# A change to a kernel

A Trainium2 kernel in raw Bass. Each change is traced through the code before it is run; then its result is given, and at the end why.

## The inputs

From the reference program:

~~~python
D_MODEL = 2048
BATCH = 1
SEQ = 256
DEPTH = 1
CHUNK = 64
D_PLE = 256
FOX_HEAD_DIM = 64
FOX_WIDTH = D_MODEL // 2
FOX_HEADS = FOX_WIDTH // FOX_HEAD_DIM
Q_BLOCK = 128
SSD_HEAD_DIM = 64
SSD_WIDTH = D_MODEL // 2
SSD_HEADS = SSD_WIDTH // SSD_HEAD_DIM
SSD_GROUPS = 2
SSD_STATE = 128
SSD_CONV = 4
SSD_CONV_DIM = SSD_WIDTH + 2 * SSD_GROUPS * SSD_STATE
MIX_WIDTH = FOX_WIDTH + SSD_WIDTH
IN_SPLITS = [
    FOX_WIDTH,
    FOX_WIDTH,
    FOX_WIDTH,
    FOX_HEADS,
    SSD_WIDTH,
    SSD_GROUPS * SSD_STATE,
    SSD_GROUPS * SSD_STATE,
    SSD_WIDTH,
    SSD_HEADS,
]
IN_COLS = int(sum(IN_SPLITS))
D_FF = 5632
FFN_CONV = 3
EPS = 1e-6
kernel_name = "hybrid_fox_ssd_convffn_ple"
_drawn_inputs = setup_inputs
def setup_inputs(seed: int = 0) -> dict:
    key = jax.random.key(seed)
    ks = jax.random.split(key, 24)
    f32 = jnp.float32
    def nrm(k, shape, scale):
        return jax.random.normal(k, shape, f32) * scale
    def gain(k, shape):
        return 1.0 + 0.05 * jax.random.normal(k, shape, f32)
    dt0 = jnp.exp(jax.random.uniform(ks[8], (DEPTH, SSD_HEADS), f32,
                                     np.log(1e-3).astype(np.float32), np.log(1e-1).astype(np.float32)))
    dt_bias = dt0 + jnp.log(-jnp.expm1(-dt0))
    return {
        "x": jax.random.normal(ks[0], (BATCH, SEQ, D_MODEL), f32),
        "p": jax.random.normal(ks[1], (DEPTH, BATCH, SEQ, D_PLE), f32),
        "mix_norm_w": gain(ks[2], (DEPTH, D_MODEL)),
        "w_in": nrm(ks[3], (DEPTH, D_MODEL, IN_COLS), D_MODEL ** -0.5),
        "fox_forget_bias": jax.random.uniform(ks[4], (DEPTH, FOX_HEADS), f32, 1.0, 4.0),
        "ssd_conv_w": nrm(ks[5], (DEPTH, SSD_CONV, SSD_CONV_DIM), SSD_CONV ** -0.5),
        "ssd_conv_b": nrm(ks[6], (DEPTH, SSD_CONV_DIM), 0.02),
        "ssd_dt_bias": dt_bias,
        "ssd_A_log": jnp.log(jax.random.uniform(ks[7], (DEPTH, SSD_HEADS), f32, 1.0, 16.0)),
        "ssd_D": gain(ks[9], (DEPTH, SSD_HEADS)),
        "ssd_norm_w": gain(ks[10], (DEPTH, SSD_WIDTH)),
        "w_out": nrm(ks[11], (DEPTH, MIX_WIDTH, D_MODEL), MIX_WIDTH ** -0.5),
        "ffn_norm_w": gain(ks[12], (DEPTH, D_MODEL)),
        "w_gate_up": nrm(ks[13], (DEPTH, D_MODEL, 2 * D_FF), D_MODEL ** -0.5),
        "ffn_conv_w": nrm(ks[14], (DEPTH, FFN_CONV, D_FF), FFN_CONV ** -0.5),
        "ffn_conv_b": nrm(ks[15], (DEPTH, D_FF), 0.02),
        "w_down": nrm(ks[16], (DEPTH, D_FF, D_MODEL), D_FF ** -0.5),
        "ple_norm_w": gain(ks[17], (DEPTH, D_MODEL)),
        "w_ple_gate": nrm(ks[18], (DEPTH, D_MODEL, D_MODEL), D_MODEL ** -0.5),
        "w_ple_proj": nrm(ks[19], (DEPTH, D_PLE, D_MODEL), D_PLE ** -0.5),
        "final_norm_w": gain(ks[20], (D_MODEL,)),
    }
def setup_inputs(seed=0):
    import zlib
    import numpy as np
    out = dict(_drawn_inputs(seed))
    spreads = {}
    factors = {'ssd_conv_b': 3.428, 'ffn_conv_b': 6.964, 'ple_norm_w': 8.0}
    for name, (base, spread) in spreads.items():
        noise = np.random.default_rng([zlib.crc32(name.encode()), seed]).standard_normal(out[name].shape)
        drawn = base * np.exp(spread * noise) if base else spread * noise
        out[name] = __import__('jax').numpy.asarray(drawn.astype(out[name].dtype))
    for name, factor in factors.items():
        out[name] = (out[name] * factor).astype(out[name].dtype)
    return out
~~~

## The kernel

This version passes the check below. Parts that the changes do not touch are left out, as marked.

~~~python
from contextlib import ExitStack
import concourse.bass as bass
from concourse import mybir
F32 = mybir.dt.float32
F32R = mybir.dt.float32r
BF16 = mybir.dt.bfloat16
ALU = mybir.AluOpType
ACT = mybir.ActivationFunctionType
AX_X = mybir.AxisListType.X
P = 128
EPS = 1e-6
MASKED = -1e30
RING = 4
CHUNK = 1024
COLS = 512
MT = COLS // P
BLK = 32
# ... lines 18 to 21 left out
def build(nc, x, p, mix_norm_w, w_in, fox_forget_bias, ssd_conv_w, ssd_conv_b, ssd_dt_bias, ssd_A_log,
          ssd_D, ssd_norm_w, w_out, ffn_norm_w, w_gate_up, ffn_conv_w, ffn_conv_b, w_down, ple_norm_w,
          w_ple_gate, w_ple_proj, final_norm_w, out):
    _, T, D = x.shape
    TT = T // P
    KD = D // P
    DP = p.shape[3]
    H = fox_forget_bias.shape[1]
    W = ssd_norm_w.shape[1]
    HD = W // H
    WT = W // P
# ... lines 33 to 54 left out
    SET_A, SET_B, SET_C, SET_D = (2, 3), (4, 5), (0, 1), (6, 7)
# ... lines 56 to 62 left out
    OUT_SETS, DOWN_SETS = (SET_B, SET_A, SET_C, SET_D), (SET_C, SET_A, SET_B, SET_D)
# ... lines 64 to 87 left out
    with ctx:
        def sb(name, shape, dt=F32):
            return ctx.enter_context(nc.sbuf_tensor(name, shape, dt))
        def sem(name):
            return ctx.enter_context(nc.semaphore(name))
# ... lines 93 to 114 left out
        def at(name, shape, dt=F32, offset=None):
            size = 4 if dt != BF16 else 2
            for n in shape[1:]:
                size *= n
            offset = top[0] if offset is None else offset
            top[0] = max(top[0], (offset + size + 31) // 32 * 32)
            assert arena + top[0] <= nc.sbuf_usable_end, (name, arena + top[0], nc.sbuf_usable_end)
            return nc.alloc_sbuf_tensor_at(name, shape, dt, offset=arena + offset)
        K1 = 1024
# ... lines 124 to 131 stand in the diff
        xdt = at("xdt", [P, TT, W], offset=32 * K1)
        xdt_parts = at("xdt_parts", [P, TT, H, 2 * HD], F32R, offset=40 * K1)
        zT = blocked("zT", 32 * K1)
        y_foxT = at("y_foxT", [P, WT, T], offset=32 * K1)
        xsT = at("xsT", [P, WT, T], offset=64 * K1)
        bcT = at("bcT", [P, 2 * G, T], offset=72 * K1)
        cbT = at("cbT", [P, G, 3 * P], offset=76 * K1)
        conv_out = at("conv_out", [P, 2, 2, T])
        early_spare = at("early_spare", [P, COLS])
        group_cols = at("group_cols", [P, TT * NB, MT, BLK], offset=top[0])
        top[0] -= 4 * COLS * TT
        prob = at("prob", [P, 2, 3 * P])
        mT = at("mT", [P, 2, 3 * P])
        y_squares = conv_out, at("y_squares", [P, 2, 2, T], offset=top[0] - 8 * 3 * P * 2)
        y_root = at("y_root", [P, T], offset=top[0] - 2 * 4 * T)
# ... lines 147 to 155 stand in the diff
        dt_tok = at("dt_tok", [P, TT, 2 * H])
        cum_tok = at("cum_tok", [P, TT, 2 * H])
        d_all, d_pairs = at("d_all", [P, H]), at("d_pairs", [P, WT])
# ... lines 159 to 198 left out
        ps = ctx.enter_context(nc.psum_tensor("ps", [P, 8, 512], F32))
# ... lines 200 to 211 left out
        gain_landed, gain_turned, gain_copied = sem("gain_landed"), sem("gain_turned"), sem("gain_copied")
# ... lines 213 to 216 left out
        pool_step, consts_made, masks_made = sem("pool_step"), sem("consts_made"), sem("masks_made")
        par_turned, par_copied, p_turned, p_hi_made, p_lo_made = map(
            sem, ("par_turned", "par_copied", "p_turned", "p_hi_made", "p_lo_made"))
        x_turned, x_new = sem("x_turned"), sem("x_new")
        blocks_made, blocks_out, cols_landed = sem("blocks_made"), sem("blocks_out"), sem("cols_landed")
        h_hi_made, h_lo_made = sem("h_hi_made"), sem("h_lo_made")
        x_squared, x_summed, root_made, rms_col_made, rms_q_made = map(
            sem, ("x_squared", "x_summed", "root_made", "rms_col_made", "rms_q_made"))
        group_left, group_turned, group_out, group_landed, conv_first = map(
            sem, ("group_left", "group_turned", "group_out", "group_landed", "conv_first"))
        conv_step, silu_made = sem("conv_step"), sem("silu_made")
        xs_turned, xdt_made, xdt_hi_made, xdt_lo_made = map(sem, ("xs_turned", "xdt_made", "xdt_hi_made", "xdt_lo_made"))
        cb_ready, cb_copied = sem("cb_ready"), sem("cb_copied")
        wfd_hi_made, wfd_lo_made, fd_ready, fd_step, fd_abs, fd_exp, a_exp = map(
            sem, ("wfd_hi_made", "wfd_lo_made", "fd_ready", "fd_step", "fd_abs", "fd_exp", "a_exp"))
        fd_copied, fd_turned, falls_made, falls_turned, cum_made, cum_turned = map(
            sem, ("fd_copied", "fd_turned", "falls_made", "falls_turned", "cum_made", "cum_turned"))
# ... lines 234 to 240 stand in the diff
            sem, ("s_ready", "max_made", "prob_made", "inv_made", "prob_normed", "prob_turned", "prob_hi_made", "prob_lo_made"))
        o_ready, y_part_made, y_made = map(sem, ("o_ready", "y_part_made", "y_made"))
        decay_made, m_made, m_hi_made, m_lo_made, yo_ready, yo_part_made, y_summed, ys_made = map(
            sem, ("decay_made", "m_made", "m_hi_made", "m_lo_made", "yo_ready", "yo_part_made", "y_summed", "ys_made"))
        z_squared = sem("z_squared")
        z_made, gated, y_squared, y_sums_made, y_root_made, y_rms_made, y_normed = map(
            sem, ("z_made", "gated", "y_squared", "y_sums_made", "y_root_made", "y_rms_made", "y_normed"))
        mix_hi_made, mix_lo_made = sem("mix_hi_made"), sem("mix_lo_made")
        ffn_step, ffn_silu, ffn_act, ffn_hi, gate_out_free = map(
            sem, ("ffn_step", "ffn_silu", "ffn_act", "ffn_hi", "gate_out_free"))
        unit_left, unit_turned, unit_out, unit_landed = map(
            sem, ("unit_left", "unit_turned", "unit_out", "unit_landed"))
# ... lines 253 to 259 left out
        def load_chunk(sp, n, src, q=0):
# ... lines 261 to 263 left out
        def load_unit_chunk(sp, n, src, q=0):
# ... lines 265 to 284 left out
        def make_lo(dve, n, q=0):
            dve.wait_ge(w_hi_made, n + RING * q + 1)
            hi, lo = parts(n)
# ... lines 288 to 290 left out
        def multiply_by_pass(pe, n, kks, banks, last, hi_made, lo_made, turn=None):
            def one_pass(parts_, h_part):
                for kk in kks:
                    for t in range(TT):
                        k = 2 * n + kk
                        mm = pe.matmul(ps[:, banks[t], :], h_part[:, k, t * P:(t + 1) * P],
# ... lines 297 to 309 left out
        UNIT_BANKS = (SET_C, SET_A)
# ... lines 311 to 330 left out
        group_landings = lambda name: (group_landed, 16 * sum(
            NB * (MT if n[0] == "q" else 1) for n in turned_names[:turned_names.index(name) + 1]))
        def group_from_dram(sp, name):
# ... lines 334 to 337 left out
            if name[0] == "z":
                sp.wait_ge(mix_lo_made, WT // 4 * (int(name[1]) + 1))
            by_quarter = group_dram.rearrange("t (i k) (j c) -> j k (t i) c", k=BLK, j=NB)
            for j in range(NB):
                rows_ = slice(j * BLK, (j + 1) * BLK)
# ... lines 343 to 357 stand in the diff
            return ps[:, bank, k % 2 * T:(k % 2 + 1) * T], k // 2 + 1
        def carried_before(norm, i):
            return NDN * (norm - 1) + i
        def carried_x(norm, k):
            return turned_cols[norm - 1][:, :, k % MT, :], 64 * (carried_before(norm, k // MT) + 1)
        by_block = lambda tile: tile.rearrange("p (a q) -> p a q", q=BLK)
# ... lines 364 to 369 left out
        def carry_back(sp, norm, i):
# ... lines 371 to 375 left out
            for j in range(NB):
                rows_ = slice(j * BLK, (j + 1) * BLK)
                sp.dma_start(turned_cols[norm - 1][rows_, :, :, :].rearrange("p a m q -> p a (m q)"),
                             by_quarter[j]).then_inc(cols_landed, 16)
        def multiply_group(pe, n, g, c, only=(0, 1), a0=0, a1=COLS):
# ... lines 381 to 384 left out
            for i, (kk, t) in enumerate(order):
                if t not in only:
                    continue
                hi, lo = (w[:, kk * COLS + a0:kk * COLS + a1] for w in parts(n))
                dst = ps[:, (g.banks if a0 == 0 else SET_D)[t], a0:a1]
# ... lines 390 to 392 left out
                mm = pe.matmul(dst, b, hi, start=False, stop=last and kk == 1)
# ... lines 394 to 399 left out
        evacuated = {n: (group_left, TT * (i + 1)) for i, n in enumerate(turned_names)}
# ... lines 401 to 407 left out
        def wait_banks(pe, name, banks):
            waits = {}
            for b in banks:
# ... lines 411 to 413 left out
                bank_user[b] = evacuated[name]
            for s, val in waits.values():
                pe.wait_ge(s, val)
# ... lines 417 to 422 stand in the diff
        e0 = end["bc"]
        pe_after, act_after, dve_after, sp_before = {}, {}, {}, {}
        def after(table, n, what, *args):
            table.setdefault(n, []).append((what, args))
        def plan():
            def all_after(n, name, *args):
                after(pe_after, n, name, *args)
                after(act_after, n + LEAD, name, *args)
# ... lines 431 to 459 left out
            after(dve_after, e0 + 6 + LEAD, "softplus")
            after(pe_after, e0 + 8, "turn_falls")
            after(dve_after, e0 + 8 + LEAD, "cumulate")
            all_after(e0 + 10, "cums")
            after(dve_after, e0 + 11 + LEAD, "make_row", 0)
            after(dve_after, e0 + 12 + LEAD, "make_row", 1)
            all_after(e0 + 14, "cb", 0)
# ... lines 467 to 472 stand in the diff
            a0 = end["v0"]
            fox_at = lambda i: a0 + i
            for i in range(H + 3):
                after(pe_after, fox_at(i), "fox", i)
                after(act_after, fox_at(i) + LEAD, "fox", i)
                after(dve_after, fox_at(i) + LEAD - 1, "fox", i)
            for b in range(WT // 2):
# ... lines 480 to 507 left out
        SIG_AT, MUL_AT, ADD_AT, SQUARE_AT, GAIN_AT = (GROUP - 1 + LEAD + j for j in (0, 1, 4, 5, 6))
        def run(table, n, steps):
            for name, args in table.get(n, ()):
                if name in steps:
                    steps[name](*args)
        def flush(table, n, steps):
# ... lines 514 to 524 stand in the diff
            x_v = x[0].rearrange("(t p) n -> p t n", p=P)
            for j, (a, b) in enumerate(X_PIECES):
                cols = slice(2 * a * P, 2 * b * P)
# ... lines 528 to 543 left out
            row = 0
# ... lines 545 to 555 left out
            steps = dict(carry_out=lambda i: carry_out(sp, 1, i), carry_back=lambda i: carry_back(sp, 1, i),
# ... lines 557 to 621 left out
        def _(pool):
            steps = [0]
# ... lines 624 to 643 left out
            select(sel_f[:, :], sel_f[:, :], ALU.not_equal, 1.0, -2 * H, 1, -1, 2 * H).then_inc(masks_made, 1)
            select(scan_keep[:, P:P + 1], scan_keep[:, P:P + 1], ALU.is_ge, 0.0, H - 1, -1, 0, 1).then_inc(masks_made, 1)
            for a in (0, T):
# ... lines 647 to 675 stand in the diff
            pool.wait_ge(silu_made, 2 * len(conv_names))
            for h in range(H):
                if h >= ROWS_AHEAD:
# ... lines 679 to 684 stand in the diff
                linked()
                link(pool.tensor_tensor(first[:, 0, :], first[:, 0, :], first[:, 1, :], ALU.add))
                linked()
            total, term = (tile[:, 0, 0, :] for tile in y_squares)
            pool.tensor_tensor(total, total, term, ALU.add).then_inc(y_squared, 1)
        @block.tensor
        def _(pe):
# ... lines 692 to 699 left out
            def turn_x(b):
# ... lines 701 to 705 left out
                for kk in range(2):
                    for t in range(TT):
                        k = 2 * b + kk
                        mm = pe.transpose(ps[:, X_BANKS[b % len(X_BANKS)], kk * T + t * P:kk * T + t * P + P],
# ... lines 710 to 725 left out
            def turn_par():
                pe.wait_ge(par_landed, 16 * 12)
                pe.wait_ge(h_lo_made, KD)
                for i, r in enumerate(par_spans):
                    mm = pe.transpose(ps[:, 1, i * P:i * P + r], par_rows[0:r, i, :], ident[0:r, 0:r])
                mm.then_inc(par_turned, 1)
            def turn_p():
                pe.wait_ge(p_landed, 16)
                pe.wait_ge(h_lo_made, KD)
                for kk in range(2):
                    for t in range(TT):
                        mm = pe.transpose(ps[:, 0, kk * T + t * P:kk * T + t * P + P],
                                          ptok[:, t, kk * P:(kk + 1) * P], ident[:, :])
                mm.then_inc(p_turned, 1)
            def fd():
                pe.wait_ge(wfd_lo_made, 1)
                for k in range(KD):
                    pe.matmul(ps[0:4 * H, TURN_BANK, 0:T], w_fd_parts[:, k, :], hHi[:, k, :],
                              start=k == 0, stop=False, skip_group_check=True)
                    mm = pe.matmul(ps[0:2 * H, TURN_BANK, 0:T], w_fd_parts[:, k, 0:2 * H], hLo[:, k, :],
                                   start=False, stop=k == KD - 1, skip_group_check=True)
                mm.then_inc(fd_ready, 1)
            def turn_fd():
                pe.wait_ge(fd_copied, 1)
                for t in range(TT):
                    mm = pe.matmul(ps[:, SPARE_BANK, t * 2 * H:(t + 1) * 2 * H], fd_raw[:, t * P:(t + 1) * P], sel_f[0:4 * H, :],
                                   start=True, stop=True, skip_group_check=True)
                mm.then_inc(fd_turned, 1)
            def turn_falls():
                pe.wait_ge(falls_made, 1)
                for t in range(TT):
                    mm = pe.transpose(ps[0:2 * H, SPARE_BANK, T + t * P:T + (t + 1) * P], fdt[:, 5, t, :], ident[:, :])
                mm.then_inc(falls_turned, 1)
            def cums():
                pe.wait_ge(cum_made, 1)
                for t in range(TT):
                    mm = pe.transpose(ps[:, SPARE_BANK, P + t * 2 * H:P + (t + 1) * 2 * H],
                                      cum[:, t * P:(t + 1) * P], ident[0:2 * H, 0:2 * H])
                mm.then_inc(cum_turned, 1)
            def cb(g):
# ... lines 766 to 770 left out
                for s, l0, width, dst in ((0, 0, T, 0), (1, P, P, T)):
                    mm = pe.matmul(ps[:, SPARE_BANK, dst:dst + width], bcT[:, g, s * P:(s + 1) * P],
                                   bcT[:, G + g, l0:l0 + width], start=True, stop=True, skip_group_check=True)
                mm.then_inc(cb_ready, 1)
            STATE_ORDER = ((probT_hi, 2 * HD, 1), (probT_lo, HD, 1), (probT_lo, HD, 0), (probT_hi, 2 * HD, 0))
            VALUE_ORDER = ((probT_hi, 2 * HD, 0), (probT_hi, 2 * HD, 1), (probT_lo, HD, 1), (probT_lo, HD, 0))
            def fox(i):
                if 2 <= i < H + 2:
                    h = i - 2
                    pe.wait_ge(prob_normed, 2 * h + 2)
                    if h >= 1:
                        pe.wait_ge(prob_lo_made, h)
# ... lines 783 to 820 stand in the diff
                    if h == 0:
                        pe.wait_ge(xdt_lo_made, 2 * TT)
                    if h >= 3:
                        pe.wait_ge(y_summed, h - 2)
                    pe.wait_ge(m_lo_made, h + 1)
                    for n, (m, width, t) in enumerate(STATE_ORDER):
                        a, b, dst = ((0, T, 0), (T, 3 * P, P))[t]
                        mm = pe.matmul(ps[0:width, s_bank(h), dst:T], xdt_parts[:, t, h, 0:width], m[:, h % 2, a:b],
                                       start=n == 0, stop=n in (1, 3), skip_group_check=True)
                    mm.then_inc(yo_ready, 1)
            def turn_xs(half):
# ... lines 832 to 838 left out
                for t in range(TT):
                    for j in range(WT // 2):
                        mm = pe.transpose(ps[:, XS_BANKS[TT * half + t], j * P:(j + 1) * P],
# ... lines 842 to 847 left out
            steps = dict(turn_par=turn_par, turn_p=turn_p, fd=fd, turn_fd=turn_fd, turn_falls=turn_falls, cums=cums, cb=cb, fox=fox,
                         ssd=ssd, turn_xs=turn_xs, gate_norm=gate_norm)
# ... lines 850 to 934 left out
        def _(act):
            def copy(dst, src, scale=1.0):
                return act.activation(dst, src, ACT.Copy, scale=scale)
# ... lines 938 to 971 left out
            def leave_z(b):
# ... lines 973 to 975 left out
            def leave_group(g):
# ... lines 977 to 984 left out
            def conv_first_tap(u):
# ... lines 986 to 993 left out
            def turn_xs(half):
# ... lines 995 to 999 left out
            def p_hi():
                act.wait_ge(p_turned, 1)
                copy(pHi[:, :, :], ps[:, 0, :]).then_inc(p_hi_made, 1)
            def square_x(t):
                for j in range(len(X_PIECES)):
                    act.wait_ge(x_landed[j], 16)
                if t > 0:
                    act.wait_ge(x_squared, t)
                act.activation(x_squares[:, :], xtok[:, t, :], ACT.Square, accum_out=x_sum[:, 0, t:t + 1]).then_inc(x_squared, 1)
            def fd():
# ... lines 1010 to 1015 left out
            def fox(i):
                if 2 <= i < H + 2:
# ... lines 1018 to 1031 stand in the diff
                    if h >= 2:
                        act.wait_ge(prob_turned, h - 1)
# ... lines 1034 to 1039 stand in the diff
                    act.wait_ge(m_made, h + 1)
                    if h >= 2:
                        act.wait_ge(yo_ready, h - 1)
                    copy(mT_hi[:, h % 2, :], mT[:, h % 2, :]).then_inc(m_hi_made, 1)
                if i >= 2:
# ... lines 1045 to 1048 left out
                    copy(y_part[:, h % 2, :], ps[HD:2 * HD, s_bank(h), 0:T]).then_inc(yo_part_made, 1)
                if i < H:
# ... lines 1051 to 1056 left out
                    row = ssd_spread[:, h % ROWS_AHEAD, :]
# ... lines 1058 to 1065 left out
            def square_z(half):
# ... lines 1067 to 1069 left out
            def gate_norm():
                act.wait_ge(y_sums_made, 1)
                act.activation(y_root[:, :], ps[:, SPARE_BANK, 0:T], ACT.Sqrt, bias=eps[:, :], scale=1.0 / W).then_inc(y_root_made, 1)
            def split_ssd(b):
                act.wait_ge(y_normed, 2 * b + 2)
                copy(mixHi[:, WT + 2 * b:WT + 2 * b + 2, :], xsT[:, 2 * b:2 * b + 2, :]).then_inc(mix_hi_made, 1)
            def leave_out(i):
                square_columns(1, i)
            def turn_out(i):
                for k in range(MT * i, MT * (i + 1)):
                    make_h(1, k, par_ffn)
            def leave_down(g):
                square_columns(2, g)
# ... lines 1083 to 1089 stand in the diff
            copy(root[:, 0:1], eps[:, :]).then_inc(tables_loaded, 1)
            act.wait_ge(gain_copied, 1)
            for n in range(len(front)):
# ... lines 1093 to 1095 left out
                if n == 0:
                    act.wait_ge(first_landed, 16)
                    copy(w_hi[:, 0, 0:COLS], w_raw[:, 0, 0:COLS]).then_inc(first_hi_made, 1)
                    act.wait_ge(w_landed[0], 16)
                    copy(w_hi[:, 0, COLS:CHUNK], w_raw[:, 0, COLS:CHUNK]).then_inc(w_hi_made, 1)
# ... lines 1101 to 1119 left out
            def ffn_unit_hi(u):
                act.wait_ge(ffn_act, u + 1)
                dst = actHi[:, 2 * u:2 * u + 2, :] if isinstance(u, int) else actHi[:, bass.ds(u * 2, 2), :]
# ... lines 1123 to 1241 left out
        def _(dve):
# ... lines 1243 to 1286 left out
            def leave_group(g):
# ... lines 1288 to 1295 left out
            def p_lo():
# ... lines 1297 to 1304 left out
            def fd():
                dve.wait_ge(fd_ready, 1)
                dve.tensor_copy(fd_raw[:, :], ps[0:4 * H, TURN_BANK, 0:T]).then_inc(fd_copied, 1)
            def logits():
# ... lines 1309 to 1316 left out
            def softplus():
# ... lines 1318 to 1325 left out
                link(dve.scalar_tensor_tensor(by_tok(1), by_tok(1), 1.0, by_tok(3), ALU.add, ALU.mult))
                link(dve.tensor_scalar(by_tok(4), by_tok(0), 0.0, None, ALU.max))
                dve.scalar_tensor_tensor(dt_tok[:, :, :], by_tok(1), 2.0, by_tok(4), ALU.mult, ALU.add).then_inc(dt_copied, 1)
                dve.wait_ge(dt_copied, 1)
                dve.wait_ge(a_exp, 1)
                dve.wait_ge(consts_made, 4)
                dve.scalar_tensor_tensor(by_tok(5), dt_tok[:, :, :], -1.0, a_tok[:, :].unsqueeze(1).to_broadcast([P, TT, 2 * H]),
# ... lines 1333 to 1339 stand in the diff
            def make_row(attention):
                c = cum[:, :]
                if not attention:
                    by_pair = d_all[:, :].rearrange("p (k e) -> p k e", e=2)
                    for e in range(2):
                        half = slice(e * HD, (e + 1) * HD)
                        ins = dve.tensor_copy(d_pairs[half, :], by_pair[half, :, e])
                    ins.then_inc(d_paired, 1)
                    dve.wait_ge(d_paired, 1)
                    dve.tensor_copy(ssd_rows[:, 0:P], c[:, 0:P]).then_inc(ssd_rows_made, 1)
# ... lines 1350 to 1356 stand in the diff
                dve.tensor_copy(cum_tok[:, :, :], turned).then_inc(dt_copied, 1)
            def cb(g):
                dve.wait_ge(cb_ready, g + 1)
                dve.wait_ge(masks_made, 6)
                dve.tensor_tensor(cbT[:, g, :], ps[:, SPARE_BANK, 0:3 * P], causal[:, :], ALU.mult).then_inc(cb_copied, 1)
            def leave_v(g):
                half = int(g.name[1])
                heads = slice(half * H // 2, (half + 1) * H // 2)
                for t in range(TT):
                    dve.wait_ge(v_hi_made, TT * half + t + 1)
                    dve.scalar_tensor_tensor(v_parts[:, t, heads, HD:2 * HD], ps[:, g.banks[t], :].rearrange("p (h d) -> p h d", d=HD),
                                             rms_col[:, t:t + 1], v_parts[:, t, heads, 0:HD],
                                             ALU.mult, ALU.subtract).then_inc(v_lo_made, 1)
# ... lines 1370 to 1382 stand in the diff
                    dve.wait_ge(prob_made, 2 * h + 2)
                    dve.reciprocal(row_inv[:, h, :], row_sum[:, h, :]).then_inc(inv_made, 1)
                    dve.wait_ge(inv_made, h + 1)
                    for t, (a, b) in enumerate(((0, P), (P, 3 * P))):
                        dve.tensor_scalar(prob[:, h % 2, a:b], prob[:, h % 2, a:b], row_inv[:, h, t:t + 1], None,
                                          ALU.mult).then_inc(prob_normed, 1)
                if 2 <= i < H + 2:
                    h = i - 2
# ... lines 1391 to 1402 stand in the diff
                    dve.wait_ge(m_hi_made, h + 1)
                    dve.tensor_tensor(mT_lo[:, h % 2, :], mT[:, h % 2, :], mT_hi[:, h % 2, :], ALU.subtract).then_inc(m_lo_made, 1)
                if i >= 2:
                    h = i - 2
                    rows_ = slice((h % 2) * HD, (h % 2 + 1) * HD)
# ... lines 1408 to 1410 left out
                    dve.tensor_tensor(y_sum[rows_, :], ps[0:HD, s_bank(h), 0:T], y_part[:, h % 2, :], ALU.add).then_inc(y_summed, 1)
                if i < H:
                    h = i
                    dve.wait_ge(decay_made, h + 1)
# ... lines 1415 to 1422 left out
            def turn_xs(half):
                heads = slice(half * H // 2, (half + 1) * H // 2)
                h0 = H + half * (H // 2)
                by_head = lambda t: t.rearrange("p (h d) -> p h d", d=HD)
# ... lines 1427 to 1472 left out
            def turn_down(g):
                for k in range(MT * g, MT * (g + 1)):
                    make_h(2, k, par_ple)
            def turn_par():
                dve.wait_ge(par_turned, 1)
# ... lines 1478 to 1484 stand in the diff
                         scale_ssd=scale_ssd, split_ssd=split_ssd,
                         leave_out=leave_out, turn_out=turn_out)
            dve.memset(idle_in[:, :], 0.0).then_inc(idle_in_made, 1)
            dve.wait_ge(gain_turned, 1)
# ... lines 1489 to 1673 left out
def kernel(**inputs):
# ... lines 1675 to 1679 left out
    for name in _INS:
        a = np.ascontiguousarray(inputs[name])
        arrays[f"in_{name}"] = a
        args.append(nc.dram_tensor(f"in_{name}", a.shape, mybir.dt.from_np(a.dtype), kind="ExternalInput").ap())
# ... lines 1684 to 1687 left out
~~~

## The check

Each version is built for the chip and then run in the instruction-level simulator with its race detector on. The run must end, and the outputs must be finite and agree with the reference within bounds. A version can fail by a data race, a semaphore race, a deadlock, NaN or inf, wrong values, a read of memory that it has not written, or a refusal by the build. The simulator fills memory that was never written with NaN and refuses most reads of bytes that still belong to an earlier tile.

## Change 1, to the kernel above

~~~diff
--- before.py
+++ after.py
@@ -124,8 +124,9 @@
         ROWS_AHEAD = 4
         NB = P // BLK
         blocked = lambda name, offset: at(name, [P, 2, TT * NB, MT, BLK], offset=offset)
-        qE, qO = (at(n, [P, WT, T], offset=a * K1) for n, a in (("qE", 0), ("qO", 56)))
-        kE, kO = (blocked(n, a * K1) for n, a in (("kE", 8), ("kO", 16)))
+        q_hi, q_lo = (at(n, [P, WT, T], F32R, offset=a * K1) for n, a in (("q_hi", 0), ("q_lo", 56)))
+        k_hi, k_lo = (at(n, [P, 2, TT * NB, MT, BLK], F32R, offset=a * K1) for n, a in (("k_hi", 8), ("k_lo", 16)))
+        q_raw, k_raw = at("q_raw", [P, WT, T], offset=56 * K1), blocked("k_raw", 16 * K1)
         probT_hi, probT_lo = (at(f"probT_{n}", [P, 2, 3 * P], F32R, offset=(24 + 3 * i) * K1) for i, n in enumerate(("hi", "lo")))
         y_part = at("y_part", [HD, 2, T], offset=30 * K1)
         v_parts = at("v_parts", [P, TT, H, 2 * HD], F32R, offset=40 * K1)
@@ -147,9 +148,9 @@
         decay, mT_hi, mT_lo = prob, probT_hi, probT_lo
         w_fd = at("w_fd", [P, KD, 2 * H], offset=24 * K1)
         w_fd_parts = at("w_fd_parts", [P, KD, 4 * H], F32R, offset=26 * K1)
-        ssd_rows, fox_rows = at("ssd_rows", [2 * H, 3 * P]), at("fox_rows", [2 * H, T])
+        ssd_rows, fox_rows = at("ssd_rows", [2 * H, 3 * P]), at("fox_rows", [2 * H, 3 * P])
         ssd_rows_dram = nc.dram_tensor("ssd_rows_dram", [H, 3 * P], F32)
-        fox_rows_dram = nc.dram_tensor("fox_rows_dram", [H, T], F32)
+        fox_rows_dram = nc.dram_tensor("fox_rows_dram", [H, 3 * P], F32)
         ssd_spread = at("ssd_spread", [P, ROWS_AHEAD, 3 * P], offset=79 * K1)
         sel_f = at("sel_f", [P, 2 * H])
         mask, causal = at("mask", [P, 3 * P]), at("causal", [P, 3 * P], offset=30 * K1 + 512)
@@ -234,7 +235,7 @@
         fox_rows_made, dt_copied = sem("fox_rows_made"), sem("dt_copied")
         d_paired = sem("d_paired")
         ssd_rows_made, ssd_rows_out, falls_bounded = sem("ssd_rows_made"), sem("ssd_rows_out"), sem("falls_bounded")
-        q_filled, fox_rows_out, fox_rows_landed = sem("q_filled"), sem("fox_rows_out"), sem("fox_rows_landed")
+        qk_hi_made, qk_lo_made, fox_rows_out, fox_mask_made = map(sem, ("qk_hi_made", "qk_lo_made", "fox_rows_out", "fox_mask_made"))
         spread_landed = [sem(f"spread_landed{s}") for s in range(ROWS_AHEAD)]
         v_hi_made, v_lo_made = sem("v_hi_made"), sem("v_lo_made")
         s_ready, max_made, prob_made, inv_made, prob_normed, prob_turned, prob_hi_made, prob_lo_made = map(
@@ -343,15 +344,18 @@
                 if name in conv_names:
                     dst = group_cols[rows_, :, :, :]
                 else:
-                    dst = {"z": (zT, zT), "k": (kE, kO)}[name[0]][j // 2][rows_, int(name[1]), :, :, :]
+                    dst = {"z": zT, "k": k_raw}[name[0]][rows_, int(name[1]), :, :, :]
                 sp.dma_start(dst.rearrange("p a m q -> p a (m q)"), by_quarter[j]).then_inc(group_landed, 16)
         def queries_from_dram(sp, name, ms):
             if ms[0] == 0:
                 sp.wait_ge(group_out, 16 * TT * (turned_names.index(name) + 1))
+                sp.wait_ge(p_turned, 1)
+                sp.wait_ge(par_turned, 1)
+                sp.wait_ge(gain_turned, 1)
             by_tile = group_dram.rearrange("t (i k) (j m q) -> j m k (t i) q", k=BLK, j=NB, m=MT)
             for j in range(NB):
                 for m in ms:
-                    dst = (qE, qO)[j // 2][j * BLK:(j + 1) * BLK, MT * int(name[1]) + m, :]
+                    dst = q_raw[j * BLK:(j + 1) * BLK, MT * int(name[1]) + m, :]
                     sp.dma_start(by_block(dst), by_tile[j, m]).then_inc(group_landed, 16)
         def turned_x(k):
             bank = X_BANKS[(k // 2) % len(X_BANKS)]
@@ -417,6 +421,7 @@
         LEAD = 3
         CARRY_OUT, CARRY_BACK, H_AFTER = LEAD + 5, LEAD + 7, LEAD + 7
         LAST_OUT, LAST_BACK, LAST_H = LEAD + 5, LEAD + 6, LEAD + 5
+        SPLIT_K, SPLIT_Q = LEAD + 6 + 3, LEAD + 6 + 5
         assert LAST_H == KU
         GROUP_OUT, GROUP_BACK, GROUP_READY, Z0_LATER = LEAD + 5, LEAD + 6, LEAD + 6, 3
         end = {g.name: done[g.name] for g in in_groups + out_groups}
@@ -467,6 +472,9 @@
             all_after(e0 + 16, "cb", 1)
             all_after(end["x0"] + 13, "turn_xs", 0)
             all_after(end["x1"] + 13, "turn_xs", 1)
+            for name, ready in (("k0", SPLIT_K), ("q0", SPLIT_Q), ("k1", SPLIT_K), ("q1", SPLIT_Q)):
+                after(act_after, end[name] + ready, "split_qk", name)
+                after(dve_after, end[name] + ready, "split_qk", name)
             b0 = end["x1"] + 17
             for i in range(H + 2):
                 all_after(b0 + i * 5 // 4, "ssd", i)
@@ -514,11 +522,17 @@
             for m in sorted(k for k in table if k >= n):
                 run(table, m, steps)
         S_BANKS = (0, 1, 7)
-        TURN_BANK, SPARE_BANK = 6, 7
+        TURN_BANK, SPARE_BANK, VALUE_BANK = 6, 7, 7
         X_BANKS = (0, 1, 6, 7)
         XS_BANKS = (0, 1, 6, 7)
         groups = {g.name: g for g in in_groups + out_groups}
         s_bank = lambda h: S_BANKS[h % 3]
+        qk_names = ("k0", "q0", "k1", "q1")
+        def qk_tiles(name):
+            half = int(name[1])
+            if name[0] == "k":
+                return [tile[:, half, :, :, :].rearrange("p a m q -> p (a m q)") for tile in (k_raw, k_hi, k_lo)]
+            return [tile[:, MT * half:MT * (half + 1), :].rearrange("p m t -> p (m t)") for tile in (q_raw, q_hi, q_lo)]
         @block.sync
         def _(sp):
             as_rows = lambda a: a.rearrange("(r p) -> r p", p=P)
@@ -647,29 +661,12 @@
                 select(mask[:, a:a + P], mask[:, a:a + P], ALU.is_ge, MASKED, 0, 1, -1, P).then_inc(masks_made, 1)
             for a in (0, T):
                 select(causal[:, a:a + P], causal[:, a:a + P], ALU.is_ge, 0.0, 0, -1, 1, P).then_inc(masks_made, 1)
-            pool.wait_ge(masks_made, 6)
-            whole_rows = lambda tile, a, n: tile[a:a + n, :, :, :, :].rearrange("p h a m q -> p (h a m q)")
-            for i, half in enumerate((whole_rows(kE, P // 2, P // 2), whole_rows(kO, 0, P // 2))):
-                pool.memset(half, 0.0).then_inc(masks_made, 1)
-                pool.wait_ge(masks_made, 7 + i)
             with nc.allow_non_contiguous_dma(reason="the forget and dt columns of w_in are 16 wide"):
                 pool.wait_ge(w_lo_made, 3)
                 pool.dma_start(w_fd[:, :, 0:H], win_v[:, :, c_f:c_f + H]).then_inc(fd_landed, 16)
                 pool.dma_start(w_fd[:, :, H:2 * H], win_v[:, :, c_dt:c_dt + H]).then_inc(fd_landed, 16)
-            pool.wait_ge(x_squared, TT)
-            pool.wait_ge(p_turned, 1)
-            pool.wait_ge(par_turned, 1)
-            for i, (q, a) in enumerate(((qE, P // 2), (qO, 0))):
-                pool.memset(q[a:a + P // 2, :, :], 0.0).then_inc(q_filled, 1)
-                pool.wait_ge(q_filled, 2 * i + 1)
-                pool.memset(q[a:a + 1, :, :], 1.0).then_inc(q_filled, 1)
-            pool.wait_ge(fox_rows_made, 1)
+            pool.wait_ge(fox_rows_made, 2)
             pool.dma_start(fox_rows_dram[:, :], fox_rows[0:H, :]).then_inc(fox_rows_out, 16)
-            pool.wait_ge(fox_rows_out, 16)
-            by_head = fox_rows_dram.rearrange("(h m e) (a q) -> e h a m q", e=2, m=MT, q=BLK)
-            for e, (keys, row) in enumerate(((kE, P // 2), (kO, 0))):
-                for half in range(2):
-                    pool.dma_start(keys[row:row + 1, half, :, :, :], by_head[e:e + 1, half, :, :, :]).then_inc(fox_rows_landed, 16)
             pool.wait_ge(ssd_rows_made, 3)
             pool.dma_start(ssd_rows_dram[:, :], ssd_rows[H:2 * H, :]).then_inc(ssd_rows_out, 16)
             pool.wait_ge(ssd_rows_out, 16)
@@ -679,6 +676,22 @@
                     pool.wait_ge(decay_made, h - ROWS_AHEAD + 1)
                 pool.dma_start(ssd_spread[:, h % ROWS_AHEAD, :], ssd_rows_dram[h:h + 1, :].to_broadcast([P, 3 * P])
                                ).then_inc(spread_landed[h % ROWS_AHEAD], 16)
+            pool.wait_ge(fox_rows_out, 16)
+            pool.wait_ge(masks_made, 6)
+            for i in range(H + 2):
+                if i < H:
+                    h = i
+                    if h < ROWS_AHEAD:
+                        pool.wait_ge(decay_made, H - ROWS_AHEAD + h + 1)
+                    else:
+                        pool.wait_ge(max_made, 2 * (h - ROWS_AHEAD) + 2)
+                    pool.dma_start(ssd_spread[:, h % ROWS_AHEAD, :], fox_rows_dram[h:h + 1, :].to_broadcast([P, 3 * P])
+                                   ).then_inc(spread_landed[h % ROWS_AHEAD], 16)
+                if i >= 2:
+                    h = i - 2
+                    pool.wait_ge(spread_landed[h % ROWS_AHEAD], 16 * (H // ROWS_AHEAD + h // ROWS_AHEAD + 1))
+                    row = ssd_spread[:, h % ROWS_AHEAD, :]
+                    pool.tensor_tensor(row, row, mask[:, :], ALU.add).then_inc(fox_mask_made, 1)
             for half, (first, second) in enumerate((tile[:, 0, :, :], tile[:, 1, :, :]) for tile in y_squares):
                 pool.wait_ge(z_squared, half + 1)
                 link(pool.tensor_tensor(first, first, second, ALU.add))
@@ -783,38 +796,37 @@
                     for b in range(3):
                         mm = pe.transpose(ps[:, TURN_BANK, b * P:(b + 1) * P], prob[:, h % 2, b * P:(b + 1) * P], ident[:, :])
                     mm.then_inc(prob_turned, 1)
-                if i >= 3:
-                    h = i - 3
-                    pe.wait_ge(prob_lo_made, h + 1)
+                if i >= 4 and i % 2 == 0:
+                    h0 = i - 4
+                    pe.wait_ge(prob_lo_made, h0 + 2)
+                    if h0 % (H // 2) == 0:
+                        pe.wait_ge(*evacuated[f"v{h0 // (H // 2)}"])
+                    if h0 >= 2:
+                        pe.wait_ge(y_made, h0)
+                    for e in range(2):
+                        for n, (probs, width, t) in enumerate(VALUE_ORDER):
+                            a, b, dst = ((0, T, 0), (T, 3 * P, P))[t]
+                            mm = pe.matmul(ps[0:width, VALUE_BANK, e * T + dst:(e + 1) * T], v_parts[:, t, h0 + e, 0:width], probs[:, e, a:b],
+                                           start=n == 0, stop=n >= 2, skip_group_check=True)
+                    mm.then_inc(o_ready, 1)
+                if i < H and i % 2 == 0:
+                    h = i
+                    half, m = h // 2 // MT, h // 2 % MT
                     if h % (H // 2) == 0:
-                        pe.wait_ge(*evacuated[f"v{h // (H // 2)}"])
-                    if h < H - 1:
-                        pe.wait_ge(prob_made, 2 * h + 4)
-                    for n, (probs, width, t) in enumerate(VALUE_ORDER):
-                        a, b, dst = ((0, T, 0), (T, 3 * P, P))[t]
-                        mm = pe.matmul(ps[0:width, s_bank(h + 1), dst:T], v_parts[:, t, h, 0:width], probs[:, h % 2, a:b],
-                                       start=n == 0, stop=n >= 2, skip_group_check=True)
-                    mm.then_inc(o_ready, 1)
-                if i < H:
-                    h = i
-                    bank = s_bank(h)
-                    if h % (H // 2) == 0:
-                        pe.wait_ge(*group_landings(("q0", "q1")[h // (H // 2)]))
+                        pe.wait_ge(qk_lo_made, 2 * half + 2)
                     if h == 0:
                         pe.wait_ge(y_summed, H)
-                        pe.wait_ge(q_filled, 4)
-                        pe.wait_ge(fox_rows_landed, 64)
-                    if h == 3:
-                        pe.wait_ge(prob_made, 2)
-                    if h >= 4:
-                        pe.wait_ge(y_made, h - 3)
-                    half, m = h // 2 // MT, h // 2 % MT
-                    queries, keys = (qE, qO)[h % 2][:, h // 2, :], (kE, kO)[h % 2][:, half, :, m, :]
-                    scores = by_block(ps[:, bank, 0:3 * P])
-                    pe.matmul(scores[:, 0:NB, :], queries[:, 0:P], keys[:, 0:NB, :],
-                              start=True, stop=False, skip_group_check=True)
-                    pe.matmul(scores[:, NB:3 * NB, :], queries[:, P:T], keys[:, :, :],
-                              start=False, stop=True, skip_group_check=True).then_inc(s_ready, 1)
+                    else:
+                        pe.wait_ge(max_made, 2 * h)
+                    passes = ((q_hi, k_hi), (q_hi, k_lo), (q_lo, k_hi))
+                    for n, (queries, keys) in enumerate(passes):
+                        for t, (a, b, blocks) in enumerate(((0, NB, NB), (NB, 3 * NB, 2 * NB))):
+                            for e in range(2):
+                                rows_ = slice(e * HD, (e + 1) * HD)
+                                mm = pe.matmul(by_block(ps[:, e, 0:3 * P])[:, a:b, :], queries[rows_, h // 2, t * P:(t + 1) * P],
+                                               keys[rows_, half, 0:blocks, m, :], start=n == 0 and t == 0, stop=n == len(passes) - 1,
+                                               skip_group_check=True)
+                    mm.then_inc(s_ready, 1)
             def ssd(i):
                 if i >= 2:
                     h = i - 2
@@ -1018,14 +1030,14 @@
                     h = i - 2
                     act.wait_ge(prob_turned, h + 1)
                     if h >= 2:
-                        act.wait_ge(o_ready, h - 1)
+                        act.wait_ge(o_ready, h // 2)
                     copy(probT_hi[:, h % 2, :], ps[:, TURN_BANK, 0:3 * P]).then_inc(prob_hi_made, 1)
-                if i >= 3:
-                    h = i - 3
-                    act.wait_ge(o_ready, h + 1)
-                    if h >= 2:
-                        act.wait_ge(y_made, h - 1)
-                    copy(y_part[:, h % 2, :], ps[HD:2 * HD, s_bank(h + 1), 0:T]).then_inc(y_part_made, 1)
+                if i >= 4 and i % 2 == 0:
+                    h0 = i - 4
+                    act.wait_ge(o_ready, h0 // 2 + 1)
+                    if h0 >= 2:
+                        act.wait_ge(y_made, h0)
+                    copy(y_part[:, :, :].rearrange("p e t -> p (e t)"), ps[HD:2 * HD, VALUE_BANK, :]).then_inc(y_part_made, 1)
                 if i < H:
                     h = i
                     act.wait_ge(max_made, 2 * h + 2)
@@ -1034,6 +1046,12 @@
                     for t, (a, b) in enumerate(((0, P), (P, 3 * P))):
                         act.activation(prob[:, h % 2, a:b], prob[:, h % 2, a:b], ACT.Exp, scale=-1.0,
                                        bias=neg_max[:, h, t:t + 1], accum_out=row_sum[:, h, t:t + 1]).then_inc(prob_made, 1)
+            def split_qk(name):
+                raw, hi, _ = qk_tiles(name)
+                act.wait_ge(*group_landings(name))
+                if name == "q0":
+                    act.wait_ge(x_squared, TT)
+                copy(hi, raw).then_inc(qk_hi_made, 1)
             def ssd(i):
                 if 1 <= i < H + 1:
                     h = i - 1
@@ -1083,7 +1101,7 @@
             def turn_down(g):
                 for k in range(MT * g, MT * (g + 1)):
                     make_h(2, k, par_ple)
-            steps = dict(leave_group=leave_group, conv_first=conv_first_tap, leave_v=leave_v, leave_z=leave_z, square_z=square_z, turn_p=p_hi, fd=fd, fox=fox, ssd=ssd, turn_xs=turn_xs,
+            steps = dict(split_qk=split_qk, leave_group=leave_group, conv_first=conv_first_tap, leave_v=leave_v, leave_z=leave_z, square_z=square_z, turn_p=p_hi, fd=fd, fox=fox, ssd=ssd, turn_xs=turn_xs,
                          conv_silu=conv_silu, split_fox=split_fox, gate_norm=gate_norm, split_ssd=split_ssd, leave_out=leave_out, turn_out=turn_out)
             act.dma_start(mix_rows[:, :], mix_norm_w[0].rearrange("(r p) -> r p", p=P)).then_inc(gain_landed, 16)
             act.wait_ge(consts_made, 4)
@@ -1333,7 +1351,7 @@
                                          ALU.mult, ALU.mult).then_inc(falls_made, 1)
             def cumulate():
                 dve.wait_ge(falls_turned, 1)
-                dve.wait_ge(masks_made, 8)
+                dve.wait_ge(masks_made, 2)
                 dve.tensor_tensor_scan(cum[:, :], scan_keep[:, :], ps[0:2 * H, SPARE_BANK, T:2 * T], 0.0,
                                        ALU.mult, ALU.add).then_inc(cum_made, 1)
                 dve.wait_ge(cum_made, 1)
@@ -1350,7 +1368,8 @@
                     dve.tensor_scalar(ssd_rows[:, P:T], c[:, P:T], c[:, P - 1:P], None, ALU.add).then_inc(ssd_rows_made, 1)
                     dve.tensor_copy(ssd_rows[:, T:3 * P], c[:, P:T]).then_inc(ssd_rows_made, 1)
                     return
-                dve.tensor_scalar(fox_rows[:, :], c, -1.0, None, ALU.mult).then_inc(fox_rows_made, 1)
+                dve.tensor_scalar(fox_rows[:, 0:P], c[:, 0:P], -1.0, None, ALU.mult).then_inc(fox_rows_made, 1)
+                dve.tensor_scalar(fox_rows[:, P:3 * P], c, -1.0, None, ALU.mult).then_inc(fox_rows_made, 1)
             def cums():
                 dve.wait_ge(cum_turned, 1)
                 turned = ps[:, SPARE_BANK, P:P + TT * 2 * H].rearrange("p (t h) -> p t h", t=TT)
@@ -1370,13 +1389,12 @@
             def fox(i):
                 if i < H:
                     h = i
-                    if h == 0:
-                        dve.wait_ge(masks_made, 4)
+                    dve.wait_ge(fox_mask_made, h + 1)
                     if h >= 2:
                         dve.wait_ge(prob_turned, h - 1)
-                    dve.wait_ge(s_ready, h + 1)
+                    dve.wait_ge(s_ready, h // 2 + 1)
                     for t, (a, b) in enumerate(((0, P), (P, 3 * P))):
-                        dve.tensor_tensor_reduce(prob[:, h % 2, a:b], ps[:, s_bank(h), a:b], mask[:, a:b], -1.0, -MASKED,
+                        dve.tensor_tensor_reduce(prob[:, h % 2, a:b], ps[:, h % 2, a:b], ssd_spread[:, h % ROWS_AHEAD, a:b], -1.0, -MASKED,
                                                  ALU.add, ALU.min, accum_out=neg_max[:, h, t:t + 1]).then_inc(max_made, 1)
                 if 1 <= i < H + 1:
                     h = i - 1
@@ -1391,12 +1409,16 @@
                     dve.wait_ge(prob_hi_made, h + 1)
                     dve.tensor_tensor(probT_lo[:, h % 2, :], ps[:, TURN_BANK, 0:3 * P], probT_hi[:, h % 2, :],
                                       ALU.subtract).then_inc(prob_lo_made, 1)
-                if i >= 3:
-                    h = i - 3
-                    dve.wait_ge(y_part_made, h + 1)
-                    at_ = (h % 2) * HD
-                    dve.tensor_tensor(y_foxT[at_:at_ + HD, h // 2, :], ps[0:HD, s_bank(h + 1), 0:T], y_part[:, h % 2, :],
-                                      ALU.add).then_inc(y_made, 1)
+                if i >= 4 and i % 2 == 0:
+                    h0 = i - 4
+                    dve.wait_ge(y_part_made, h0 // 2 + 1)
+                    for e in range(2):
+                        dve.tensor_tensor(y_foxT[e * HD:(e + 1) * HD, h0 // 2, :], ps[0:HD, VALUE_BANK, e * T:(e + 1) * T], y_part[:, e, :],
+                                          ALU.add).then_inc(y_made, 1)
+            def split_qk(name):
+                raw, hi, lo = qk_tiles(name)
+                dve.wait_ge(qk_hi_made, qk_names.index(name) + 1)
+                dve.tensor_tensor(lo, raw, hi, ALU.subtract).then_inc(qk_lo_made, 1)
             def ssd(i):
                 if 1 <= i < H + 1:
                     h = i - 1
@@ -1478,7 +1500,7 @@
                 for i, r in enumerate(par_spans):
                     ins = dve.tensor_copy(par[:, i, 0:r], ps[:, 1, i * P:i * P + r])
                 ins.then_inc(par_copied, 1)
-            steps = dict(leave_group=leave_group, turn_par=turn_par, turn_p=p_lo, fd=fd, logits=logits, softplus=softplus,
+            steps = dict(split_qk=split_qk, leave_group=leave_group, turn_par=turn_par, turn_p=p_lo, fd=fd, logits=logits, softplus=softplus,
                          cumulate=cumulate, make_row=make_row,
                          cums=cums, cb=cb, conv_taps=conv_taps, fox=fox, ssd=ssd, turn_xs=turn_xs,
                          leave_v=leave_v, split_fox=split_fox, gate_mul=gate_mul, gate_norm=gate_norm,
~~~

### Trace

1. Hunks in order.
 - Tiles: `q_hi` at 0, `q_lo` and `q_raw` at 56K, `k_hi` at 8K, `k_lo` and `k_raw` at 16K replace `qE/qO/kE/kO`.
 - `fox_rows` and its DRAM copy widen from T to 3P.
 - Semaphores: `q_filled` and `fox_rows_landed` go; `qk_hi_made`, `qk_lo_made` and `fox_mask_made` arrive.
 - SP: keys and queries land in the raw tiles, and queries gain three waits.
 - Plan: `split_qk` is added on ACT and DVE. `VALUE_BANK` is 7.
 - Pool: the memsets and the `masks_made` 6 wait go, fox rows are spread through `ssd_spread`, and the mask is added there.
 - PE: scores are made for a head pair in banks 0 and 1 in three passes; values for a pair go to bank 7.
 - ACT and DVE: matching pair counts, `split_qk`, and `cumulate` waits for 2 instead of 8.

2. Aliased tiles. `q_lo` shares bytes with `q_raw`, and `k_lo` with `k_raw`. ACT waits `group_landings(name)`, copies raw to hi and increments `qk_hi_made`. DVE waits `qk_names.index(name) + 1` and writes `raw - hi` over raw, element for element. The DMA, the ACT read and the DVE overwrite are therefore chained. Each tile is [P, 2048] in 4-byte elements, 8 KiB, so 0, 8K, 16K and 56K do not collide; `v_parts` fills 40K to 56K and `probT_hi` starts at 24K.

3. Earlier owners. The old Pool code filled halves of `kE/kO` at 8K and 16K right after the masks, which suggests those bytes had no early owner. The old fill of `qE/qO` waited `x_squared`, `p_turned` and `par_turned`. Now SP waits `p_turned`, `par_turned` and `gain_turned` before 56K, and ACT waits `x_squared` TT before writing `q_hi`. The owners at 0 and 56K are declared in left-out lines, but these waits cover the ones the old code guarded.

4. Can `qk_hi_made` count the wrong split? `b0 = end["x1"] + 17` and the `qk_names` order suit k0, q0, k1, q1. The ready offsets are 12 and 14 after each group's end, so the splits keep that order if the groups do; the group list is left out. `group_dram` is one buffer, and its guarding lines are left out too.

5. Scores. At i=0, h=0, PE waits `qk_lo_made` 2 and `y_summed` 16. For n=0, t=0, e=0 reads partitions 0 to 63 into bank 0 and e=1 reads 64 to 127 into bank 1, both with start. t=1 writes columns 128 to 383 without start, onto bits just cleared, so it overwrites; n=1 and n=2 add. Different row tiles never share a bank here, which answers the Trainium skill's PSUM warning about concurrent row tiles. Shapes: stationary [64,128], moving [64,4,32] then [64,8,32]. The hi and lo operands are F32R on both sides and are written through F32R tiles.

6. Bank reuse. At i=2 PE waits `max_made` 4, meaning heads 0 and 1 are out of banks 0 and 1. At i=14 it waits 28, heads 0 to 13. DVE head h waits `s_ready` h//2+1: head 3 waits 2, incremented at i=2. At i=8 `qk_lo_made` must be 4, from the q1 split, which the plan places at end of q1 plus 14.

7. Values. At i=4, h0=0, PE waits `prob_lo_made` 2, produced by DVE fox(3). For e=0 the start clears bank 7 and fills columns 0 to 255. The start for e=1 clears the bits again, but e=0 is already complete and its data stays; e=1 fills columns 256 to 511. At i=6 it waits `y_made` 2, from DVE fox(4). The last is i=18, h0=14, inside `range(H + 3)`: all sixteen heads are covered.

8. ACT and DVE slots. Head 2 overwrites `probT_hi` slot 0 after `o_ready` 1, the pair that read it; head 3 waits 1; head 4 waits 2. `probT_lo` follows through `prob_hi_made`. `y_part` of pair 1 waits `y_made` 2. PE fox(4) transposes head 2 (needs DVE fox(3)), emits values, then scores (needs `max_made` 8, DVE fox(3)); ACT fox(4) waits only on PE fox(4); DVE fox(4) then takes `y_part_made` 1. No cycle closes.

9. Spread slots. Fox h=0 reuses the slot of ssd head 12 after `decay_made` 13; h=3 waits 16. Head 4 waits `max_made` 2. The mask add for h waits 16·(4 + h//4 + 1): 80 for heads 0 to 3, 128 for 12 to 15, the four ssd loads per slot being counted first. At i=6 the load waits for head 2's max, whose mask was added at i=4. The Pool operands are all SBUF, so its PSUM ban is not touched.

10. Row contents. `fox_rows` columns 0 to 127 hold `-c[0:P]` and 128 to 383 hold all of `-c`, matching the score layout. Two increments meet `fox_rows_made` 2. The per-query term cancels in softmax, as it already had to with the old ones row.

11. Removed waits. `masks_made` now shows six increments; Pool and `cb` wait 6, and `cumulate` waits 2, where `scan_keep` is the second. But `turn_fd` on PE reads `sel_f` after only `fd_copied`. Did the removed Pool wait order the `sel_f` select before the `w_fd` DMA, and so before PE? Formerly yes. Now only Pool program order stands between that select and the DMA, with `w_lo_made` 3 in between. PE's opening waits and the helper `select` are left out, so the edge is neither shown nor refuted. In time the gap is huge: two DMAs, a split and sixteen matmul pairs follow, so the values would be right. This remains a possible race.

12. Bank 7 afterwards. `gate_norm` uses `SPARE_BANK` 7 while the last value pair is read at fox(18). Its sums come after ACT squares and Pool adds; the plan lines that place them are left out. Half 1 of `y_squares` lies on `prob`, so a late place is likely but not shown.

13. Weighing. The pair counts, banks, slots and layouts all agree on first, middle and last trips. The riskiest new access is the scores overwriting banks 0 and 1, closed by `pe.wait_ge(max_made, 2 * h)`. The leading doubt is the lost ordering of `sel_f`, then bank 7 at `gate_norm`; either would appear as a data race. The forecast is a pass, with that reservation.

Verdict before the run: it passes the check (chance of passing: 64 in 100).

### Result

The version failed with a data race.

~~~text
RaceCondition: Single-core race (core 0)
READ(sel_f_78) without proper synchronization with prior op WRITE(sel_f_78) which is Pool instruction #16, but this READ is only synchronized with Pool instructions through #15.
Prior Instruction I-1352 :  PL TensorScalarAffineSelect out=[dt.float32@sel_f_78_set:[[32, 128], [1, 32]]] in=[R[Pool_val_1065353216_1353], dt.float32@sel_f_78_set:[[32, 128], [1, 32]]] base=-32 pattern=[[-1, 32]] channel_multiplier=1 compare_op=AluOpType.not_equal fill_value=nan  update:S[masks_made]++1
Current Instruction I-1765 :  PE Matmult wait:S[fd_copied]>=1 out=[dt.float32@ps_set+3584:[[4096, 128], [1, 32]]] in=[dt.float32@sel_f_78_set:[[32, 64], [1, 32]], dt.float32@fd_raw_99_set:[[256, 64], [1, 128]]] start_tensor_calc=True stop_tensor_calc=True tile_size=(64, 128) tile_position=(0, 0) 
~~~

## Trying a fix

Step 11 of the trace found this fault. Instruction 1765 is the `turn_fd` matmul, waiting only `fd_copied` 1; Pool #16, instruction 1352, is the `sel_f` select, and PE is ordered only through #15. The repair restores the Pool wait for `masks_made` 6 before the `w_fd` loads.

~~~diff
--- before.py
+++ after.py
@@ -662,4 +662,5 @@
             for a in (0, T):
                 select(causal[:, a:a + P], causal[:, a:a + P], ALU.is_ge, 0.0, 0, -1, 1, P).then_inc(masks_made, 1)
+            pool.wait_ge(masks_made, 6)
             with nc.allow_non_contiguous_dma(reason="the forget and dt columns of w_in are 16 wide"):
                 pool.wait_ge(w_lo_made, 3)
~~~

The six mask increments now precede the `w_fd` loads, whose data reaches PE through `fd_landed`, `wfd_lo_made`, `fd_ready` and `fd_copied`, as likely before the change. The wait counts every increment, so `cumulate` can keep 2, and it waits on earlier Pool work only, so no deadlock arises. A second fault may have been hidden: the early owners of 0 and 56K, or bank 7 at `gate_norm`, rest on left-out lines. A pass is somewhat more likely than not. Chance of passing: 68 in 100.

The patched version passed the check.

The pass bears out the cause; the patched version was not run on a chip. The patch cures the fault by restoring one removed line, and the pair scores stay. It holds the `w_fd` loads back until the selects have completed, as the code before change 1 did. A wait for `masks_made` in `turn_fd` is another place. The part of the chain through `fd_landed` rests on left-out lines, as the forecast's "likely" allows. The later Pool wait for 6 is now redundant.

## Why change 1 failed

The rule is on the Trainium skill's GPSIMD page: completion gates what waits on an instruction's semaphore, not the next Pool instruction. Before the change, the Pool waits for 6 and `7 + i` finished the selects ahead of the `w_fd` loads.

On a chip, two DMAs, a split and the `fd` matmuls lie between the pair; whether stale bytes would ever be read is unclear and not run.

The trace in hindsight. Step 11 reached the exact pair and the removed wait and kept it as a possible race, but played it down: "In time the gap is huge ... so the values would be right." Elapsed time is not an order, and the check fails on a race even when values are right. Step 11 itself said "only Pool program order" remained, which is not completion. PE's opening waits are left out, so some doubt was fair, but step 13 should have ranked the lost edge above a pass.

Step 1 says the wait for 6 goes; in fact it is moved, since the new code waits for 6 after `fox_rows_out`, too late for `turn_fd`. Step 12's doubt about bank 7 at `gate_norm` was not borne out: the patched version leaves those lines alone and passes in the simulator. Step 8 is wrong that ACT fox(4) waits only on PE fox(4): its `act.wait_ge(max_made, 2 * h + 2)` also needs DVE fox(4), but DVE takes that max before it waits on ACT fox(4), so still no cycle closes.

To carry over. When a change deletes or moves a wait on one engine, list the accesses that relied on it through a later DMA or semaphore, on other engines too, such as the read of `sel_f` in `turn_fd`, and demand for each an order that remains, from a wait or an explicit drain; a long gap in time is not one.
